# A change to a kernel

A Trainium2 kernel in raw Bass. Each change is traced through the code before it is run; then its result is given, and at the end why.

## The inputs

From the reference program:

~~~python
D_MODEL = 1024
BATCH = 1
SEQ = 256
DEPTH = 2
CHUNK = 64
CONV_CH = 512
CONV_WIDTH = 3
GLA_HEADS = 4
GLA_DK = 64
GLA_DV = 128
GLA_KW = GLA_HEADS * GLA_DK
GLA_VW = GLA_HEADS * GLA_DV
GATE_RANK = 16
GATE_NORMALIZER = 16.0
GATE_LOG_MIN = -1.0
MIX_WIDTH = CONV_CH + GLA_VW
IN_WIDTH = 3 * CONV_CH + 2 * GLA_KW + 2 * GLA_VW + GATE_RANK
IN_SPLITS = (
    CONV_CH,
    2 * CONV_CH,
    3 * CONV_CH,
    3 * CONV_CH + GLA_KW,
    3 * CONV_CH + 2 * GLA_KW,
    3 * CONV_CH + 2 * GLA_KW + GLA_VW,
    3 * CONV_CH + 2 * GLA_KW + 2 * GLA_VW,
)
D_FF = 2816
N_EXPERTS = 8
TOP_K = 2
D_FF_EXPERT = 2816
N_DENSE = (DEPTH + 1) // 2
N_MOE = DEPTH // 2
DEEPNORM_ALPHA = (2.0 * DEPTH) ** 0.25
DEEPNORM_BETA = (8.0 * DEPTH) ** -0.25
LN_EPS = 1e-5
RMS_EPS = 1e-6
N_A = DEPTH // 2
N_B = DEPTH - N_A
PLE_DIM = 256
FOX_HEADS = 16
FOX_HEAD_DIM = D_MODEL // FOX_HEADS
FOX_IN = 3 * D_MODEL + FOX_HEADS
FOX_GATE_BIAS = 3.0
MLA_HEADS = 16
QK_NOPE_DIM = 128
BLOCK_Q = 128
def setup_inputs(seed=0):
    out = dict(first_inputs(seed))
    for name, value in second_inputs(seed + 1).items():
        if name != "x":
            out[name + "_2"] = value
    return out
def setup_inputs(seed=0):
    import zlib
    import numpy as np
    out = dict(_drawn_inputs(seed))
    spreads = {}
    factors = {'gk_b': 8.0,
     'gla_norm_w': 5.828,
     'ple_b_gate_2': 8.0,
     'fox_b_f_2': 44.576,
     'mla_q_norm_2': 8.0,
     'kv_norm_2': 8.0}
    for name, (base, spread) in spreads.items():
        noise = np.random.default_rng([zlib.crc32(name.encode()), seed]).standard_normal(out[name].shape)
        drawn = base * np.exp(spread * noise) if base else spread * noise
        out[name] = __import__('jax').numpy.asarray(drawn.astype(out[name].dtype))
    for name, factor in factors.items():
        out[name] = (out[name] * factor).astype(out[name].dtype)
    return out
~~~

## The kernel

This version passes the check below. Parts that the changes do not touch are left out, as marked.

~~~python
from contextlib import ExitStack
from functools import partial
import numpy as np
import concourse.bass as bass
from concourse import mybir
F32 = mybir.dt.float32
F32R = mybir.dt.float32r
U32 = mybir.dt.uint32
ALU = mybir.AluOpType
ACT = mybir.ActivationFunctionType
AX = mybir.AxisListType
P = 128
S = 256
T = S // P
D = 1024
# ... lines 16 to 85 left out
def mixer_loads():
    order = [(4 * (c - 2) + 2 * h, 0, ("chunk", c, h)) for c in range(8) for h in range(2)]
    order += [(ADA_AT[i - 2] if i >= 2 else -4 + i, 1, ("ada", i, 0)) for i in range(len(ADA_AT))]
    return [load for _, _, load in sorted(order, key=lambda item: item[:2])]
# ... lines 90 to 95 left out
for _name, _w in (("ident", P), ("shift1", P), ("shift2", P), ("cross1", P), ("cross2", P), ("cum", P),
# ... lines 97 to 100 left out
NCONST = _col
def constants():
# ... lines 103 to 108 left out
    put("ident", j == i)
# ... lines 110 to 128 left out
class Tally:
    DELTA = {
        "start": dict(),
        "ada": dict(w=2),
        "mod": dict(src=2),
        "tr8": dict(tg=4),
        "gla": dict(g=12, w=6, dve=2, pool=2, lo=24, lin=18),
        "out1": dict(w=2, acc=2, lo=8, lin=4),
        "out2": dict(w=4, acc=2, lo=16, lin=12),
        "ln": dict(dve=2, pool=2, free=1, src=2, ln=1),
        "trs8": dict(tg=4, act=4),
        "trs16": dict(tg=8, act=8),
# ... lines 141 to 144 left out
        "fox": dict(g=12 + GROUPS, tg=GROUPS, w=6, act=2 + GROUPS, dve=2, acc=4, free=4, src=2, lo=24, lin=18),
        "mla": dict(g=24 + 24 + GROUPS, tg=2 + 4 + GROUPS, w=7, act=2 + GROUPS, dve=3, pool=2, acc=8, free=8, src=2),
        "ple": dict(g=4, tg=1, w=3, act=2, acc=2, lo=8, lin=6),
    }
    def __init__(self):
        self.g = self.tg = self.w = self.d = self.act = self.dve = 0
        self.pool = self.acc = self.free = self.src = self.ln = self.lo = self.lin = 0
    def after(self, kind):
        new = Tally()
        e = self.DELTA[kind]
        new.g, new.tg = self.g + e.get("g", 0), self.tg + e.get("tg", 0)
        new.w, new.d = self.w + e.get("w", 0), self.d + e.get("d", 0)
        new.act, new.dve = self.act + e.get("act", 0), self.dve + e.get("dve", 0)
        new.pool, new.acc = self.pool + e.get("pool", 0), self.acc + e.get("acc", 0)
        new.free, new.src = self.free + e.get("free", 0), self.src + e.get("src", 0)
        new.ln, new.lo = self.ln + e.get("ln", 0), self.lo + e.get("lo", 0)
        new.lin = self.lin + e.get("lin", 0)
        return new
def stages():
    plan = [("start", 0), ("ada", 0)]
    for l in range(DEPTH):
        plan += [("mod", 0), ("trs8", "src"), ("gla", l), ("trs8", "src"), ("out1", ("w_out", l)),
                 ("ln", ("mod", 2)), ("mod", 3), ("trs8", "src")]
        plan += [("ffn", "dense")] if l % 2 == 0 else [("router", 0), ("moe", 0)]
        plan += [("ln", ("mod", 5))]
        plan += [("ada", l + 1)] if l + 1 < DEPTH else []
    for i in range(DEPTH):
        if i:
            plan += [("tr8", "x"), ("kvdown", 0)]
        plan += [("trs8", "x"), ("ffn", ("ffn1", i)), ("ln", ("half", 0))]
        plan += [("tr8", "x"), ("mla", 0), ("trs16", "src"), ("out2", ("mla", 0))] if i else \
                [("trs8", "x"), ("fox", 0), ("trs8", "src"), ("out1", ("fox", 0))]
# ... lines 177 to 182 stand in the diff
    for kind, _ in plan:
        tallies.append(tallies[-1].after(kind))
    steps = [(kind, arg, t, plan[max(i - 1, 0)][0]) for i, ((kind, arg), t) in enumerate(zip(plan, tallies))]
    def woven(i):
        kinds = [plan[j][0] if j < len(plan) else None for j in range(i, i + 4)]
        if kinds[0] == "ln" and kinds[1] == "trs8":
            return i + 1
        if kinds[0] == "ln" and kinds[1:3] == ["mod", "trs8"]:
            return i + 2
        return None
    tied = {woven(i): i for i in range(len(plan)) if woven(i)}
    def late_half(i):
        return i in tied and plan[i + 1][0] in ("ffn", "ple")
    def split_early(i):
        kind, _, n, _ = steps[i + 1]
        if kind in ("gla", "fox", "out1", "out2", "ple", "ffn"):
            return kind, n
        return None, None
    with ExitStack() as ctx:
        def sb(name, cols, dt=F32, rows=P):
            return ctx.enter_context(nc.sbuf_tensor(name, [rows, cols], dt))
        def sem(name):
            return ctx.enter_context(nc.semaphore(name))
        G = ctx.enter_context(nc.psum_tensor("G", [P, 2, 512], F32))
        TB = ctx.enter_context(nc.psum_tensor("TB", [P, 2, 512], F32))
        A = ctx.enter_context(nc.psum_tensor("A", [P, 4, 512], F32))
# ... lines 209 to 213 left out
        con = sb("con", NCONST)
# ... lines 215 to 257 left out
        def C(name):
            a, b = CONST_COLS[name]
            return con[:, a:b]
        ident, ones = C("ident"), C("ones")
# ... lines 262 to 272 left out
        src = area(4096, T, D)
# ... lines 274 to 355 left out
        g_read = sem("g_read")
# ... lines 357 to 359 left out
        acc_free = sem("acc_free")
# ... lines 361 to 452 left out
        ada_spread = sem("ada_spread")
        ada_read = sem("ada_read")
# ... lines 455 to 471 left out
        def raw_piece(n, at):
            kind = PIECES[at][0]
            if kind == "down":
                j = DOWN_PIECES.index(at)
                return down[j // 2 % 2][:, (j % 2) * 1024:(j % 2 + 1) * 1024], moe_down_full[j % DOWN_RING], j, DOWN_RING
            j = UP_PIECES.index(at)
            return (wide[(n.w + j // 4) % RW][:, (j % 4) * 1024:(j % 4 + 1) * 1024], moe_full[j % WIDE_RING], j, WIDE_RING)
        def raw_loads(at):
# ... lines 480 to 482 left out
            j = same.index(at)
            loads = [16 * (2 if PIECES[b][0] == "both" else 1) for b in same[j % ring::ring]]
            return sum(loads[:j // ring + 1]), sum(loads)
        def linear_bank(c, b):
            return (TB if c % 2 else G)[:, b, :]
        def gla_bank(c, b):
            return (G if c % 2 else TB)[:, b, :]
        def ada_loads(l, i):
            return 10 * l + i // RD + 1
        def turn_order(i, groups, before):
            if before == "gla":
# ... lines 494 to 510 left out
        def _(sp):
# ... lines 512 to 520 left out
            def fill(view_k, kt, cols, freed_by):
# ... lines 522 to 538 left out
            def fill_ada(l):
# ... lines 540 to 552 left out
                if l == 0:
                    sp.dma_start(con[:, :], I["con"]).then_inc(s_con, 16)
# ... lines 555 to 574 left out
            for kind, arg, n, _ in steps:
                if kind == "ada":
                    fill_ada(arg)
                elif kind == "gla":
# ... lines 579 to 585 left out
                elif kind in ("out1", "out2"):
# ... lines 587 to 590 left out
                    for c in range(D // cols):
                        fill(v[:, :, c * cols:(c + 1) * cols], kt, cols, (lo_ready, n.lo + 4 * c + 4))
# ... lines 593 to 654 left out
                elif kind == "kvdown":
                    fill(kview(I["kv_w_down_2"]), KD, KVLORA + ROPE, (g_done, n.g + 2))
                elif kind == "fox":
                    v = kview(I["fox_w_in_2"][0])
                    for c in range(6):
                        fill(v[:, :, c * 512:(c + 1) * 512], KD, 512, (lo_ready, n.lo + 4 * c + 4))
                elif kind == "mla":
                    kv = I["kv_w_up_2"].rearrange("(k p) h d -> p k (h d)", p=P)
                    fill(kv[:, :, 0:2048], 2, 2048, (g_done, n.g + 12))
                    fill(kview(I["mla_w_dq_2"][0]), KD, QLORA, (dq_done, 2))
                    fill(kv[:, :, 2048:4096], 2, 2048, (g_done, n.g + 24))
                    v = I["mla_w_uq_2"][0].rearrange("(k p) h d -> p k (h d)", p=P)
                    cols = 4 * (NOPE + ROPE)
                    for c in range(4):
                        fill(v[:, :, c * cols:(c + 1) * cols], 3, cols, (g_done, n.g + 24 + 6 * c + 6))
                elif kind == "ple":
                    v = kview(I["ple_w_gate_2"][arg])
                    for c in range(2):
                        fill(v[:, :, c * 512:(c + 1) * 512], KD, 512, (lo_ready, n.lo + 4 * c + 4))
                    fill(kview(I["ple_w_proj_2"][arg]), 2, D, (acc_done, n.acc + 2))
            for t in range(T):
                sp.wait_ge(src_ready, tallies[-1].src - T + t + 1)
# ... lines 677 to 679 left out
        def _(pe):
# ... lines 681 to 691 left out
            def mm(o, lhsT, rhs, start, stop):
                return nc.tensor.matmul(o, lhsT, rhs, start=start, stop=stop, skip_group_check=True)
            def tok(t):
                return slice(t * P, (t + 1) * P)
            def project(g, t, aT, kt, rhs_of, cols):
                open_g(g)
                for k in range(kt):
                    last = mm(G[:, g % 2, 0:cols], aT[:, k, tok(t)], rhs_of(k), k == 0, k == kt - 1)
                return last.then_inc(g_done, 1)
            def project_T(g, lhs_of, aT, kt):
                open_g(g)
                for k in range(kt):
                    last = mm(G[:, g % 2, 0:S], lhs_of(k), aT[:, k, :], k == 0, k == kt - 1)
                return last.then_inc(g_done, 1)
            def transposes(tg, blocks):
                open_t(tg)
                for b, block_in in enumerate(blocks):
                    last = nc.tensor.transpose(TB[:, tg % 2, b * P:(b + 1) * P], block_in, ident)
                return last.then_inc(t_done, 1)
            def attention(n, g0, tg0, act0, scores_of, vcols):
                filled = [j for j, _, _ in bank_filled(vcols)]
                for i in range(GROUPS + 3):
# ... lines 714 to 724 left out
                    if i >= 3:
# ... lines 726 to 728 left out
                        if j == 0:
                            pe.wait_ge(acc_free, n.free)
                        if vcols == VH and t:
                            pe.wait_ge(acc_free, n.free + heads[0] // 4 + 1)
                        for k, h in enumerate(heads):
# ... lines 734 to 739 left out
                            for b in range(t + 1):
                                last = mm(o, pbT[:, j % 2, k * (t + 1) + b, :], v[:, b, h * vcols:(h + 1) * vcols],
                                          b == 0, b == t)
                        if j in filled:
                            last.then_inc(acc_done, 1)
            uhv = uh[:, :].rearrange("p (k s) -> p k s", k=KD)
            ulv = ul[:, :].rearrange("p (k s) -> p k s", k=KD)
            hthv = hth[:, :].rearrange("p (f s) -> p f s", f=2)
            htlv = htl[:, :].rearrange("p (f s) -> p f s", f=2)
            def mm3(o, a_hi, a_lo, b_hi, b_lo, start, stop):
# ... lines 750 to 756 stand in the diff
            def linear(n, chunks, act_hi, act_lo, kpp, open_chunk, out_of, done, per_bank, turned=(), second_half=None, between=None):
                for c in range(chunks):
                    for q in range(4):
                        pe.wait_ge(lo_ready, n.lo + 4 * c + q + 1)
                        if q == 0:
                            open_chunk(c)
                        hi = l_hi[q % 2][:, :].rearrange("p (k c) -> p k c", k=kpp)
                        lo = l_lo[q % 2][:, :].rearrange("p (k c) -> p k c", k=kpp)
                        if second_half and c == 0 and q < 2:
                            head_products(n, q, second_half, act_hi, act_lo, out_of)
# ... lines 767 to 810 left out
            def head_products(n, q, second_half, act_hi, act_lo, out_of):
# ... lines 812 to 822 left out
                second_half()
# ... lines 824 to 830 left out
            def run(n, units, walk, past, first_of, last_of, fresh_acc):
# ... lines 832 to 847 left out
                def down_product(j, c):
                    if j in first_of:
                        pe.wait_ge(acc_free, fresh_acc(j))
# ... lines 851 to 869 left out
                def turn(j, c):
# ... lines 871 to 873 left out
                    for f in range(2):
                        for t in range(T):
                            last = nc.tensor.transpose(TB[:, (n.tg + j) % 2, f * S + t * P:f * S + (t + 1) * P],
                                                       hid[:, 0, t, tok(f)], ident)
# ... lines 878 to 887 left out
            def run_dense(n, second_half):
# ... lines 889 to 912 left out
                def up_by_tile(j, c):
                    for t in range(T):
                        for q in range(4):
# ... lines 916 to 926 left out
                            if j == 0 and t == 0 and q == 2 and second_half:
                                second_half()
# ... lines 929 to 934 left out
                def down_product(j, c):
                    if j == 0:
                        pe.wait_ge(acc_free, n.free)
# ... lines 938 to 942 left out
                def turn(j, c):
# ... lines 944 to 946 left out
                    for f in range(2):
                        for t in range(T):
                            last = nc.tensor.transpose(TB[:, (n.tg + j) % 2, f * S + t * P:f * S + (t + 1) * P],
                                                       hid[:, 0, t, tok(f)], ident)
                    last.then_inc(t_done, 1)
                def turn_tile(t):
# ... lines 953 to 955 left out
                    for f in range(2):
                        last = nc.tensor.transpose(TB[:, tg % 2, f * S + t * P:f * S + (t + 1) * P], hid[:, 0, t, tok(f)],
                                                   ident)
# ... lines 959 to 987 left out
            def run_packed(n):
                def up_piece(p, kind, e, u, q, bank):
                    at = PIECE_AT[kind, e, u, q]
                    pe.wait_ge(lo_ready, n.lo + p * PAIR + at + 1)
                    for kk in range(2):
                        k = 2 * q + kk
                        row = e * 1024 + k * P
                        last = mm3(G[:, bank, :], uh[:, row:row + P], ul[:, row:row + P],
# ... lines 996 to 1012 left out
                def turn(p, e, u):
# ... lines 1014 to 1019 left out
                    for f in range(unit_chunks(u)):
                        last = nc.tensor.transpose(TB[:, unit % 2, tok(f)], gated[:, unit % 2, tok(f)], ident)
                    last.then_inc(moe_turned, 1)
                def turn_picks(p):
                    for e in range(2):
                        for t in range(T):
                            last = nc.tensor.transpose(TB[:, 1, tok(2 * e + t)],
                                                       pick[:, t * S + e * P:t * S + e * P + P].bitcast(F32), ident)
                    last.then_inc(moe_back_turned, 1)
                def slot_weights(p):
                    if p:
                        pe.wait_ge(moe_silu, p * 2 * UNITS - 1)
                    for e in range(2):
                        for t in range(T):
                            col = 2 * p + e
                            last = mm(G[:, 0, e:e + 1], pick[:, t * S + e * P:t * S + e * P + P].bitcast(F32),
                                      route[:, t, col:col + 1], t == 0, t == 1)
                    last.then_inc(moe_slot_sum, 1)
                def scatter(p, e, t, bank):
                    pe.wait_ge(moe_packed, 2 * p + e + 1)
                    pe.wait_ge(moe_packed_lo, 2 * p + e + 1)
                    if t and bank == 2 * e:
                        pe.wait_ge(moe_added, 2 * (2 * p + e) + 1)
                    for half in range(2):
                        cols = slice(half * 512, half * 512 + 512)
                        back = put_back[:, e * S + t * P:e * S + t * P + P]
                        mm(A[:, bank + half, :], back, packed_hi[:, cols], True, False)
                        last = mm(A[:, bank + half, :], back, packed_lo[:, cols], False, True)
                    last.then_inc(moe_scattered, 1)
                def gather(p, j):
# ... lines 1050 to 1053 left out
                    for half, evacuated, at in ((l_hi, moe_u_hi, 0), (l_lo, moe_u_lo, 1)):
                        if p or j:
                            pe.wait_ge(evacuated, 4 * p + j)
                        for cc in range(2):
                            for t in range(T):
                                last = mm(A[:, at, cc * S:(cc + 1) * S], half[t][:, tok(2 * j + cc)],
# ... lines 1060 to 1067 left out
                        pe.wait_ge(moe_u_lo, 4 * (p + 1))
                        pe.wait_ge(moe_slot_w, p + 1)
                    if unit:
                        pe.wait_ge(moe_silu, unit)
                    for q in range(4):
                        up_piece(p, "gate", e, u, q, 0)
                def ups(p, e, u):
                    unit = p * 2 * UNITS + e * UNITS + u
                    if unit:
                        pe.wait_ge(moe_product, unit)
# ... lines 1078 to 1083 stand in the diff
                    gather(0, j)
                for p in range(PAIRS):
                    for e in range(2):
                        for u in range(UNITS - 1):
                            gates(p, e, u)
                            before = unit_before(e, u)
                            if before:
                                turn(p, *before)
                            if u in (1, 2) and (p or e):
                                scatter(*((p, 0) if e else (p - 1, 1)), u - 1, 0 if e else 2)
# ... lines 1094 to 1116 left out
            def run_all(n, i):
# ... lines 1118 to 1141 left out
                def turn(e, u):
                    pe.wait_ge(moe_product, i * (2 * UNITS) + (e * UNITS + u + 1))
                    for f in range(unit_chunks(u)):
                        for t in range(T):
                            last = nc.tensor.transpose(TB[:, f // 2, (f % 2) * S + t * P:(f % 2) * S + t * P + P],
                                                       gated[:, t, tok(f)], ident)
# ... lines 1148 to 1165 left out
            def ada_product(row, k, bank):
                for j in range(4):
                    last = mm(bank[32 * j:32 * j + 32, :], condT[:, k:k + 1].to_broadcast([P, 32]),
                              row[:, j * 512:(j + 1) * 512], k == 0, k == KD - 1)
                last.then_inc(ada_used, 1)
            def ada_mini(l, i, k, bank):
                pe.wait_ge(mini_full[i % RD], 16 * ada_loads(l, i))
                ada_product(down[i % RD][:, :], k, bank)
            def ada_spread_rows(group, banks, js=range(4)):
                pe.wait_ge(ada_rows_ready, group + 1)
                for j in js:
# ... lines 1177 to 1180 left out
                    mm(banks[j % len(banks)], ones[32 * j:32 * j + 1, :], ada_rows[32 * j:32 * j + 1, :], True, True) \
# ... lines 1182 to 1192 left out
            second_half = None
            for index, (kind, arg, n, before) in enumerate(steps):
                if kind == "ada":
                    pe.wait_ge(g_read, n.g) if n.g else None
                    if arg == 0:
                        pe.wait_ge(s_c, 16)
                        pe.wait_ge(one_ready, 1)
                        for k in range(KD):
                            last = mm(TB[:, 0, k:k + 1], c_row[:, tok(k)], one, True, True)
                        last.then_inc(c_turned, 1)
                        pe.wait_ge(cond_ready, 1)
                    for k in range(KD):
                        if k in GROUP_0_WIDE:
                            h = GROUP_0_WIDE.index(k)
                            w = n.w + h // 2
                            pe.wait_ge((wide_full, wide_full2)[h % 2][w % RW], NEED_WIDE * (w // RW + 1))
                            ada_product(wide[w % RW][:, h % 2 * ADA_COLS:(h % 2 + 1) * ADA_COLS], k, G[:, 0, :])
                        else:
                            ada_mini(arg, GROUP_0_DOWN.index(k), k, G[:, 0, :])
                    pe.wait_ge(s_con, 16)
                    ada_spread_rows(3 * arg, (G[:, 1, :], G[:, 0, :]))
# ... lines 1214 to 1220 stand in the diff
                elif kind in ("trs8", "trs16"):
                    pe.wait_ge(t_evac, n.tg)
                    groups = 4 if kind == "trs16" else 2
# ... lines 1224 to 1232 stand in the diff
                        for t in range(T):
                            pe.wait_ge(g_read, n.g - 1 + t)
                            transposes(n.tg + T + t, [src[:, t, tok(k)] for k in range(4)])
# ... lines 1236 to 1250 stand in the diff
                        pe.wait_ge(gla_low_lo, arg + 1)
                        for k in range(KD):
                            cols = slice(k * RANK, (k + 1) * RANK)
                            last = mm3(A[0:RANK, 0, 0:S], low_hi[:, cols], low_lo[:, cols], uhv[:, k, :], ulv[:, k, :],
                                       k == 0, k == KD - 1)
                        last.then_inc(gla_low, 1)
                    def logits():
                        pe.wait_ge(s_gla, 64 * (arg + 1))
                        pe.wait_ge(gla_low_T, arg + 1)
                        for t in range(T):
                            o = A[:, 1, t * KW:(t + 1) * KW]
                            mm(o, ones[0:1, :], gkb[0:1, :], True, False)
                            last = mm(o, glowT[0:RANK, tok(t)], gkw2[0:RANK, :], False, True)
                        last.then_inc(gla_logit, 1)
                    def decay_sums():
                        pe.wait_ge(gla_gk, arg + 1)
                        for t in range(T):
                            for a in range(2):
                                last = mm(A[:, 0, t * 4 + a * 2:t * 4 + a * 2 + 2], gk[:, t, tok(a)], C("chunks"), True, True)
                        last.then_inc(gla_dec, 1)
                    def running_sums(t):
                        if t:
                            pe.wait_ge(gla_dec_ready, arg + 1)
                        bank = A[:, 1 - t, :]
                        mm(bank[:, 0:KW], C("cum"), gk[:, t, :], True, True)
                        mm(bank[:, KW:2 * KW], C("suffix"), gk[:, t, :], True, True).then_inc(gla_cum, 1)
                    def turn_q_k():
                        pe.wait_ge(gla_scaled, T * (arg + 1))
                        for bank in range(2):
                            for j in range(2 * T):
                                a, t = divmod(j, T)
                                block = kinv[:, t, tok(a)] if bank else proj[:, t, C_Q + a * P:C_Q + (a + 1) * P]
                                last = nc.tensor.transpose(A[:, bank, tok(j)], block, ident)
                            last.then_inc(gla_turned, 1)
                    def scores():
                        pe.wait_ge(gla_turns, 2 * (arg + 1))
                        for f in range(2):
                            r = slice(DK * f, DK * f + DK)
                            for j in range(2 * T):
                                a, t = divmod(j, T)
                                last = mm(A[:, f, tok(j)], gkT[r, a, tok(t)], gqT[r, a, tok(t)], True, True)
                            last.then_inc(gla_scores, 1)
                    def chunk_state(c):
# ... lines 1294 to 1299 left out
                        for a in range(2):
                            last = mm(A[:, c % 2, a * KW:(a + 1) * KW], proj[r, t, C_K + a * P:C_K + (a + 1) * P],
                                      proj[r, t, C_V + a * KW:C_V + (a + 1) * KW], True, True)
                        last.then_inc(gla_kv, 1)
                    def heads_out(t):
                        pe.wait_ge(gla_state, 2 * arg + t + 1)
                        bank = A[:, 1 - t, :]
                        for h in range(HEADS):
                            mm(bank[:, tok(h)], stm[:, h % 2, T * (h // 2) + t, :],
                               proj[:, t, C_V + h * DV:C_V + (h + 1) * DV], h == 0, False)
                        for f in range(2):
                            c = 2 * t + f
                            if c:
                                q = slice(CHUNK * f, CHUNK * f + CHUNK)
                                for a in range(2):
                                    last = mm(bank[q, a * KW:(a + 1) * KW],
# ... lines 1316 to 1318 left out
                    def conv_sum(t):
# ... lines 1320 to 1322 left out
                        mm(o, C("shift1"), z1[:, t, :], True, False)
                        if t:
                            mm(o, C("cross1"), z1[:, t - 1, :], False, False)
                            mm(o, C("cross2"), proj[:, t - 1, C_H:C_H + CONV], False, False)
                        mm(o, C("shift2"), proj[:, t, C_H:C_H + CONV], False, True).then_inc(gla_conv, 1)
                    def between(c, q):
                        p = 4 * c + q
                        if p in ADA_AT:
                            i = ADA_AT.index(p)
# ... lines 1332 to 1358 left out
                    if n.free:
                        pe.wait_ge(acc_free, n.free)
                    low_product()
                    linear(n, 6, uhv, ulv, 2, open_banks(n), gla_bank, g_done, True, between=between)
                elif kind in ("out1", "out2"):
                    pe.wait_ge(t_evac, n.tg)
                    pe.wait_ge(acc_free, n.free)
# ... lines 1366 to 1377 left out
                elif kind == "ffn":
                    run_dense(n, second_half)
                elif kind == "moe":
# ... lines 1381 to 1386 left out
                    with pe.Else():
                        pe.wait_ge(acc_free, n.free)
# ... lines 1389 to 1391 left out
                elif kind == "router":
# ... lines 1393 to 1401 left out
                    for t in range(T):
                        last = nc.tensor.transpose(G[:, (n.g + 1) % 2, t * EXPERTS:(t + 1) * EXPERTS], logit_T[:, tok(t)],
                                                   ident[0:EXPERTS, 0:EXPERTS])
                    last.then_inc(g_done, 1)
                    pe.wait_ge(dve_ready, n.dve + 2)
                    for t in range(T):
                        g = n.g + 2 + t
                        open_g(g)
                        last = mm(G[:, g % 2, 0:EXPERTS], C("tri"), member[:, t, :], True, t == 0)
                        if t:
                            mm(G[:, g % 2, 0:EXPERTS], ones, member[:, 0, :], False, True)
                            mm(G[:, g % 2, EXPERTS:2 * EXPERTS], ones, member[:, 0, :], True, False)
                            last = mm(G[:, g % 2, EXPERTS:2 * EXPERTS], ones, member[:, 1, :], False, True)
                        last.then_inc(g_done, 1)
                elif kind == "kvdown":
                    pe.wait_ge(t_evac, n.tg)
                    wide_ready(n.w)
# ... lines 1419 to 1424 stand in the diff
                elif kind == "fox":
                    pe.wait_ge(t_evac, n.tg)
                    def gate_products(c, q):
                        if (c, q) == (1, 3):
                            pe.wait_ge(gate_lo_ready, 1)
                            pe.wait_ge(s_attn, 64)
                            pe.wait_ge(acc_free, n.free)
                            for t in range(T):
                                o = A[:, t, 0:FOX_H]
                                mm(o, ones[0:1, :], bfrow[0:1, :], True, False)
# ... lines 1435 to 1439 left out
                        if (c, q) == (3, 3):
                            pe.wait_ge(dve_ready, n.dve + 2)
                            for t in range(T):
                                o = A[0:FOX_H, 2, tok(t)]
                                last = mm(o, fls[:, t, :], C("tri"), True, t == 0)
                                if t:
                                    last = mm(o, fls[:, 0, :], ones, False, True)
# ... lines 1447 to 1451 left out
                    def fox_scores(o, t, h):
                        mm(o, fqT[:, h // 2, tok(t)], fkz[:, h, 0:P * (t + 1)], True, False)
                        return mm(o, ident[:, h:h + 1].to_broadcast([P, P]), ncT[:, 0:P * (t + 1)], False, True)
                    attention(n, n.g + 12, n.tg, n.act + 2, fox_scores, FOX_D)
                elif kind == "mla":
# ... lines 1457 to 1459 left out
                    pe.wait_ge(acc_free, n.free)
                    for t in range(T):
                        for k in range(KD):
                            last = mm(A[:, t, 0:QLORA], uT[:, k, tok(t)], wv[:, k, :], k == 0, k == KD - 1)
# ... lines 1464 to 1484 left out
                    def mla_scores(o, t, h):
                        mm(o, qnT[:, h, tok(t)], knT[:, h, 0:P * (t + 1)], True, False)
                        return mm(o, qrT[:, h // 2, tok(t)], krz[:, h % 2, 0:P * (t + 1)], False, True)
                    attention(n, n.g + 48, n.tg + 6, n.act + 2, mla_scores, VH)
                elif kind == "ple":
                    linear(n, 2, uhv, ulv, 2, open_banks(n), linear_bank, g_done, True, second_half=second_half)
# ... lines 1491 to 1494 left out
                    pe.wait_ge(acc_free, n.free)
                    wide_ready(n.w + 2)
                    wv = slot(n.w + 2, 2, D)
                    for t in range(T):
                        for half in range(2):
                            for k in range(2):
                                last = mm(A[:, 2 * t + half, :], pT[:, k, tok(t)],
# ... lines 1502 to 1504 left out
        def _(act):
# ... lines 1506 to 1512 left out
            def evac(tg, dst, cols=4 * P, rows=P, func=ACT.Copy, scale=1.0):
                act.wait_ge(t_done, tg + 1)
                nc.scalar.activation(flat(dst), TB[0:rows, tg % 2, 0:cols], func, scale=scale).then_inc(t_evac, 1)
# ... lines 1516 to 1554 left out
            def gather_rows(group, bank):
# ... lines 1556 to 1558 left out
                nc.scalar.activation(ada_rows[:, :], bank, ACT.Copy).then_inc(ada_rows_ready, 1)
# ... lines 1560 to 1586 left out
            def run_packed(n):
                def round_piece(p, at):
                    raw, full, _, _ = raw_piece(n, at)
# ... lines 1590 to 1592 left out
                def silu(p, e, u, bank, cols):
# ... lines 1594 to 1596 left out
                    nc.scalar.activation(sg[:, 0:cols], G[:, bank, 0:cols], ACT.Silu).then_inc(moe_silu, 1)
                def turned(p, e, u):
# ... lines 1599 to 1601 left out
                    nc.scalar.activation(hth[:, 0:cols], TB[:, unit % 2, 0:cols], ACT.Copy).then_inc(moe_hi, 1)
                def back(p):
# ... lines 1604 to 1606 left out
                    nc.scalar.activation(put_back[:, :], TB[:, 1, :], ACT.Copy) \
# ... lines 1608 to 1653 left out
            def run_all(n, i):
                def round_piece(at):
                    raw, full, _, _ = raw_piece(n, at)
# ... lines 1657 to 1673 left out
                def turned(e, u):
                    act.wait_ge(moe_turned, i * (2 * UNITS) + (e * UNITS + u + 1))
                    for b in range(unit_chunks(u) // 2):
                        last = nc.scalar.activation(all_hi[:, b * 512:(b + 1) * 512], TB[:, b, :], ACT.Copy)
# ... lines 1678 to 1686 left out
            def run_dense(n):
# ... lines 1688 to 1691 left out
                def turned(j, c):
                    act.wait_ge(t_done, c + (n.tg + 1))
                    nc.scalar.activation(hth[:, :], TB[:, (n.tg + j) % 2, :], ACT.Copy).then_inc(act_ready, 1)
                def turned_tile(t):
# ... lines 1696 to 1698 left out
                    nc.scalar.activation(hth[:, :].rearrange("p (f s) -> p f s", f=2)[at],
                                         TB[:, tg % 2, :].rearrange("p (f s) -> p f s", f=2)[at], ACT.Copy) \
# ... lines 1701 to 1738 left out
            for index, (kind, arg, n, before) in enumerate(steps):
                if kind == "start":
                    act.wait_ge(c_turned, 1)
                    nc.scalar.activation(condT, TB[:, 0, 0:KD], ACT.Silu).then_inc(cond_ready, 1)
# ... lines 1743 to 1746 left out
                elif kind in ("trs8", "trs16"):
                    next_kind, m = split_early(index)
# ... lines 1749 to 1753 left out
                    groups = 4 if kind == "trs16" else 2
                    dst = (yh if kind == "trs16" else uh)[:, :].rearrange("p (k s) -> p k s", k=4 * groups)
                    for i in range(T * groups):
                        t, j = turn_order(i, groups, before)
                        act.wait_ge(t_done, n.tg + i + 1)
                        nc.scalar.activation(dst[:, 4 * j:4 * j + 4, t * P:(t + 1) * P],
                                             TB[:, (n.tg + i) % 2, :].rearrange("p (k s) -> p k s", k=4), ACT.Copy) \
# ... lines 1761 to 1774 left out
                elif kind == "tr8":
                    if plan[index + 1][0] == "mla":
                        kv_read(n, 0)
                    for i in range(2 * T):
                        t, j = divmod(i, 2)
                        act.wait_ge(t_done, n.tg + i + 1)
                        nc.scalar.activation(uT[:, 4 * j:4 * j + 4, t * P:(t + 1) * P],
                                             TB[:, (n.tg + i) % 2, :].rearrange("p (k s) -> p k s", k=4), ACT.Copy) \
                            .then_inc(t_evac, 1)
                elif kind == "gla":
# ... lines 1785 to 1790 left out
                    def exponentials(t):
                        act.wait_ge(gla_cum, T * arg + t + 1)
                        bank = A[:, 1 - t, :]
                        nc.scalar.activation(e3[:, t, 0:2 * KW], bank, ACT.Exp)
                        nc.scalar.activation(e3[:, t, 2 * KW:3 * KW], bank[:, 0:KW], ACT.Exp, scale=-1.0).then_inc(gla_exp, 1)
# ... lines 1796 to 1803 left out
                    for p in range(2, 24):
# ... lines 1805 to 1813 left out
                        if p == 9:
                            for bank, dst in enumerate((gqT, gkT)):
                                act.wait_ge(gla_turned, 2 * arg + bank + 1)
                                nc.scalar.activation(flat(dst), A[:, bank, :], ACT.Copy).then_inc(gla_turns, 1)
# ... lines 1818 to 1842 left out
                elif kind == "router":
                    act.wait_ge(src_ready, n.src)
                    for t in range(T):
                        nc.scalar.activation(l_hi[t][:, :], src[:, t, :], ACT.Copy).then_inc(moe_src_hi, 1)
# ... lines 1847 to 1892 left out
        def _(pool):
# ... lines 1894 to 1917 left out
            def root(dve, width):
                a = CONST_COLS["minushalf"][0]
                for t in range(T):
                    pool.wait_ge(dve_ready, dve + t + 1)
                    nc.gpsimd.tensor_tensor(rstd[:, t, 0:width], ve[:, t, 0:width], con[:, a:a + width],
# ... lines 1923 to 1935 left out
            for index, (kind, arg, n, _) in enumerate(steps):
                if kind == "gla":
# ... lines 1938 to 1940 left out
                elif kind == "ln":
                    root(n.dve, 1)
                    pool.wait_ge(src_ready, n.src + (4 if (woven(index) or 0) == index + 2 else 2))
# ... lines 1944 to 1960 left out
        def _(dve):
# ... lines 1962 to 1990 left out
            def attention(n, g0, tg0, max0, fox):
                banks = bank_filled(FOX_D if fox else VH)
                mask = con[:, CONST_COLS["open"][0]:CONST_COLS["causal"][1]]
                for i in range(GROUPS + 4):
                    if i < GROUPS:
# ... lines 1996 to 2001 left out
                        bank = G[:, (g0 + i) % 2].rearrange("p (h s) -> p h s", h=len(heads))
                        shut = (mask if t else C("causal")).unsqueeze(1).to_broadcast([P, len(heads), cols])
                        if fox:
                            V.tensor_tensor(part, bank, shut, ALU.add).then_inc(g_read, 1)
# ... lines 2006 to 2014 left out
                dve.wait_ge(acc_free, n.free + len(banks))
            def weighted(n, at, t, b, fox):
# ... lines 2017 to 2020 left out
                V.tensor_tensor((src if fox else src2)[:, t, b * 512:(b + 1) * 512].rearrange("p (h d) -> p h d", h=size),
                                A[:, 2 * t + b if fox else b, :].rearrange("p (h d) -> p h d", h=size),
                                rinv[:, t, heads].unsqueeze(2).to_broadcast([P, size, width]), ALU.mult) \
                    .then_inc(acc_free, 1)
# ... lines 2025 to 2047 left out
            def resters(n, units, past, by_tile=False):
                def piece(j, c, q):
                    to = q
                    if q < 4:
                        raw = wide[(n.w + j) % RW][:, q * 1024:(q + 1) * 1024]
                        count = up_pieces(c, q)
                    else:
                        raw = down[(n.d + j) % RD][:, (q - 4) * 1024:(q - 3) * 1024]
                        count = down_pieces(c, q - 4, units)
                        if by_tile and j == units - 1:
                            to = q - 4
                    dve.wait_ge(hi_ready, past * 6 + count + n.lo)
                    V.tensor_tensor(w_lo[to][:, :], raw, w_hi[to][:, :].bitcast(F32), ALU.subtract).then_inc(lo_ready, 1)
                return piece
            def run_packed(n):
# ... lines 2063 to 2077 left out
                def add(p, e, t, bank):
                    first = p == 0 and e == 0
# ... lines 2080 to 2250 left out
            def modulate(t, row):
                link(V.scalar_tensor_tensor(out=src[:, t, :], in0=mod[:, row + 1, :], scalar=1.0, in1=x[:, t, :],
                                            op0=ALU.add, op1=ALU.mult))
                V.tensor_tensor(src[:, t, :], src[:, t, :], mod[:, row, :], ALU.add).then_inc(src_ready, 1)
# ... lines 2255 to 2290 left out
            def woven_norm(index, arg, n, before):
# ... lines 2292 to 2299 left out
                if before == "moe":
                    dve.wait_ge(acc_free, n.free)
# ... lines 2302 to 2308 left out
                if row is not None:
                    dve.wait_ge(src_ready, n.src + 1)
# ... lines 2311 to 2320 left out
                V.tensor_copy(nmax[0:1, 0:1], mv[0:1, 0, 0:1]).then_inc(acc_free, 1)
# ... lines 2322 to 2326 left out
                if row is not None:
                    dve.wait_ge(src_ready, n.src + 3)
# ... lines 2329 to 2331 left out
                dve.wait_ge(src_ready, n.src + 2 * step)
            for index, (kind, arg, n, before) in enumerate(steps):
# ... lines 2334 to 2472 left out
                elif kind == "ln":
                    for t in range(T):
# ... lines 2475 to 2477 left out
                        if t:
                            V.tensor_copy(nmax[0:1, 0:1], mv[0:1, 0, 0:1]).then_inc(acc_free, 1)
# ... lines 2480 to 2482 left out
                    dve.wait_ge(src_ready, n.src + 2)
# ... lines 2484 to 2641 left out
def kernel(**inputs):
# ... lines 2643 to 2646 left out
    for name in NAMES:
        a = np.ascontiguousarray(inputs[name])
        arrays[f"in_{name}"] = a
        aps[name] = nc.dram_tensor(f"in_{name}", a.shape, mybir.dt.from_np(a.dtype), kind="ExternalInput").ap()
    arrays["in_con"] = constants()
    aps["con"] = nc.dram_tensor("in_con", (P, NCONST), F32, kind="ExternalInput").ap()
# ... lines 2653 to 2656 left out
~~~

## The check

Each version is built for the chip and then run in the instruction-level simulator with its race detector on. The run must end, and the outputs must be finite and agree with the reference within bounds. A version can fail by a data race, a semaphore race, a deadlock, NaN or inf, wrong values, a read of memory that it has not written, or a refusal by the build. The simulator fills memory that was never written with NaN and refuses most reads of bytes that still belong to an earlier tile.

## Change 1, to the kernel above

~~~diff
--- before.py
+++ after.py
@@ -177,6 +177,9 @@
         plan += [("ln", ("plain", 0)), ("trs8", "x"), ("ffn", ("ffn2", i)), ("ln", ("half", 0)),
                  ("trs8", "x"), ("ple", i), ("ln", ("gate", 0))]
     return plan
+CLOCK_FILL = {3: (2, 0, 0), 5: (3, 0, 2), 9: (7, 4, 0), 14: (2, 0, 0), 16: (3, 0, 2), 20: (4, 12, 0), 24: (12, 6, 0),
+              27: (4, 6, 0), 29: (0, 0, 1), 32: (4, 0, 0), 35: (4, 0, 0), 38: (4, 6, 0), 40: (0, 0, 3), 48: (3, 0, 2),
+              51: (4, 0, 0)}
 def build(nc, I, out):
     plan = stages()
     tallies = [Tally()]
@@ -750,7 +753,11 @@
                 mm(o, a_hi, b_hi, start, False)
                 mm(o, a_hi, b_lo, False, False)
                 return mm(o, a_lo, b_hi, False, stop)
-            def half_turn(tg, t, ready, view):
+            def keep_clock(count, bank, cols=512):
+                for _ in range(count):
+                    mm(bank[:, 0:cols], ident, con[:, 0:cols], True, True)
+            def half_turn(tg, t, ready, view, fill):
+                keep_clock(fill, G[:, 1, :])
                 pe.wait_ge(src_ready, ready)
                 for j in range(2):
                     transposes(tg + 2 * t + j, [view[:, t, tok(4 * j + k)] for k in range(4)])
@@ -1078,6 +1085,7 @@
                     for q in range(4):
                         up_piece(p, "up", e, u, q, 1)
                 pe.wait_ge(acc_free, n.free)
+                keep_clock(6, A[:, 3, :])
                 pe.wait_ge(moe_src_hi, T)
                 pe.wait_ge(moe_src_lo, T)
                 for j in range(4):
@@ -1214,7 +1222,10 @@
                 elif kind == "tr8":
                     if plan[index + 1][0] == "mla":
                         kv_up(n, 0)
+                    fill = CLOCK_FILL.get(index, (0, 0, 0))
+                    pe.wait_ge(g_read, n.g)
                     for t in range(T):
+                        keep_clock(fill[t], G[:, 1, :])
                         pe.wait_ge(src_ready, n.src - T + t + 1)
                         for j in range(2):
                             transposes(n.tg + 2 * t + j, [x[:, t, tok(4 * j + k)] for k in range(4)])
@@ -1224,9 +1235,11 @@
                     view = x if arg == "x" else (src if kind == "trs8" else src2)
                     first = n.src - (2 if before == "mod" and index in tied else 1)
                     second_half = None
+                    fill = CLOCK_FILL.get(index, (0, 0, 0))
                     if before == "gla":
                         layer = plan[index - 1][1]
                         pe.wait_ge(g_read, n.g - 2)
+                        keep_clock(fill[0], TB[:, (n.tg + 1) % 2, :])
                         for t in range(T):
                             pe.wait_ge(gla_y, T * layer + t + 1)
                             transposes(n.tg + t, [src[:, t, tok(4 + k)] for k in range(4)])
@@ -1236,15 +1249,23 @@
                         pe.wait_ge(gla_conv_read, T * (layer + 1))
                         pe.wait_ge(ada_read, 4 * (3 * layer + 2))
                         pe.wait_ge(ada_rows_ready, 3 * layer + 3)
+                        keep_clock(fill[2], G[:, 1, :])
                         continue
+                    if n.g:
+                        pe.wait_ge(g_read, n.g)
                     if late_half(index):
-                        half_turn(n.tg, 0, first, view)
-                        second_half = partial(half_turn, n.tg, 1, n.src, view)
+                        half_turn(n.tg, 0, first, view, fill[0])
+                        keep_clock(fill[2], G[:, 1, :])
+                        second_half = partial(half_turn, n.tg, 1, n.src, view, fill[1])
                         continue
                     for t in range(T):
+                        keep_clock(fill[t], G[:, 1, :])
                         pe.wait_ge(src_ready, n.src if t else first)
                         for j in range(groups):
+                            if kind == "trs16" and (t or j):
+                                keep_clock(2, G[:, 1, :], 256)
                             transposes(n.tg + groups * t + j, [view[:, t, tok(4 * j + k)] for k in range(4)])
+                    keep_clock(fill[2], G[:, 1, :])
                 elif kind == "gla":
                     pe.wait_ge(t_evac, n.tg)
                     def low_product():
@@ -1419,6 +1440,8 @@
                     wv = slot(n.w, KD, KVLORA + ROPE)
                     for t in range(T):
                         project(n.g + t, t, uT, KD, lambda k: wv[:, k, :], KVLORA + ROPE)
+                    pe.wait_ge(acc_free, n.free)
+                    keep_clock(5, A[:, 3, :])
                     pe.wait_ge(dve_ready, n.dve + 3)
                     transposes(n.tg, [ckv[:, t, tok(k)] for k in range(2) for t in range(T)])
                     transposes(n.tg + 1, [krd[:, t, :] for t in range(T)])
~~~

### Trace

1. Hunks in diff order.
- `CLOCK_FILL`: a table of plan index to three filler counts.
- `keep_clock`: fp32 matmuls, `ident` by `con[:, 0:cols]`, start and stop True, no increment. `half_turn` gains `fill` and writes `G[:, 1, :]` before its `src_ready` wait.
- `run_packed`: 6 fillers into `A[:, 3, :]` after `acc_free`.
- `tr8`: new `g_read >= n.g`, then fillers in G bank 1.
- `trs8`/`trs16`: `fill`. In the gla branch, fillers go into `TB[:, (n.tg + 1) % 2, :]`, with a trailing group in G bank 1. Otherwise there is `if n.g: pe.wait_ge(g_read, n.g)`, fillers in G bank 1, and 256-column fillers for `trs16`.
- `kvdown`: new `acc_free >= n.free`, 5 fillers into A bank 3.

2. Plan indices by hand: 0 start, 1 ada, 2 mod, 3 trs8, 4 gla, 5 trs8, 6 out1, 7 ln, 8 mod, 9 trs8, 10 ffn, 11 ln, 12 ada, 13 mod, 14 trs8, 15 gla, 16 trs8, 17 out1, 18 ln, 19 mod, 20 trs8, 21 router, 22 moe, 23 ln, 24 trs8, 25 ffn, 26 ln, 27 trs8, 28 fox, 29 trs8. Then 32, 35 and 40 are trs8, 38 and 43 tr8, 39 kvdown, 44 mla, 45 trs16, 48 and 51 trs8. Every table key lands on a transpose step, and tuples have three entries, so `fill[t]` for t = 0, 1 is in range.

3. Are the operands legal and written? `ident` is [128, 128], the moving part is [128, 512] fp32, and the output is one 2 KiB bank. The constants include at least ident, shift1, shift2, cross1, cross2 and cum at 128 columns each, 768 in all, so 0:512 exists. `pe.wait_ge(s_con, 16)` stands in the ada branch at index 1, ahead of the first filler at index 3. Closed.

4. Do the new `g_read` waits hang? `n.g` is the count of all groups before the step, and the ada branch already waits `g_read` at `n.g`. At index 3, `n.g` is 0 and the wait is skipped. At 9 it is 12, the gla groups. At 45 it takes in the mla groups, whose reads DVE makes before it can produce `src2`. At 43, `kv_up(n, 0)` runs first, but the wait asks only for earlier groups and that index has no fill. No cycle is visible.

5. Index 5, gla branch: `n.tg` = 4, so the first three fillers go to TB bank 1. `g_read >= n.g - 2` = 10 of 12: chunks 0 to 4 are read, and `gla_bank` puts chunk 4 in TB, so TB holds nothing unread from `linear`. The trailing two go to G bank 1, which held chunk 5. The loop with `pe.wait_ge(g_read, n.g - 1 + t)` reaches `n.g` at t = 1 before them. Both writes are ordered.

6. Late halves: index 9 has fill[1] = 4 and index 24 has 6. These run inside `run_dense` at `j == 0 and t == 0 and q == 2`, between accumulating products of tile 0. Does tile 0 sit in G bank 1? A start matmul clears the written-bits of a whole bank on the quadrants it writes (Trainium skill, PSUM page), so that would destroy the partial sum. The bank expression is in left-out lines; at index 10 `n.g` is 12, even, so a parity-based choice would give bank 0. This stays open. The steps before ple, 35 and 51, have fill[1] = 0, so they raise nothing.

7. Index 3: what was last in G bank 1? The ada branch ends with `ada_spread_rows(3 * arg, (G[:, 1, :], G[:, 0, :]))`. With `banks[j % len(banks)]`: j = 0 to bank 1, j = 1 to bank 0, j = 2 to bank 1, j = 3 to bank 0. Each spread is a broadcast row for another engine to read, and those reads are counted by `ada_read`, four per group.

8. Which wait makes PE see the read of j = 2? The reuse wait inside the loop is left out. Two-bank rotation needs j = 2 to await read 0 and j = 3 to await read 1; neither need covers reads 2 and 3. The mod step prints no PE work. At index 3, `n.g` is 0, so no wait executes there. `late_half(3)` is false because no ln precedes it. The loop starts with `keep_clock(fill[0], G[:, 1, :])`, fill[0] = 2, and only afterwards `pe.wait_ge(src_ready, n.src if t else first)`.

9. Before the change the next PE write to G came after that `src_ready` wait. `modulate` reads `mod[:, row + 1, :]` and `mod[:, row, :]`, hence src_ready implied that all four spread banks had been consumed. The filler is hoisted above the only printed ordering. Two fp32 identity products can overwrite bank 1 while the j = 2 row is being read. The PSUM page says a TensorE write with another engine's access to one bank and quadrant raises a collision.

10. Index 14 repeats it: ada(1) spreads group 3 into the same banks, fill is (2, 0, 0), and `if n.g` does execute. But `"ada": dict(w=2)` adds nothing to g, so `g_read` says nothing about ada spreads. The gla branch, by contrast, explicitly waits `ada_read` at `4 * (3 * layer + 2)`.

11. Remaining places. In moe, A bank 3 is filled after `acc_free >= n.free`; later `down_product` starts each bank with True, so no filler value is accumulated. In kvdown, the added `acc_free` wait orders the A bank 3 fill after the earlier ln reads, and the following steps also start fresh. For `trs16`, the 256-column fillers follow `g_read >= n.g`. At index 24, G bank 1 was last read by moe products, and each `turn` waits `moe_product` for its unit. Nothing else stands out.

12. Weighing: the strongest suspicion is index 3, where PE writes G bank 1 with no printed wait on the j = 2 `ada_read`. It comes first in the program and repeats at 14. The residual doubt is the left-out part of `ada_spread_rows`, which might drain its readers. The dense late half is a second, weaker doubt. The forecast is a race on PSUM between the filler matmul and the reader of the spread row.

Verdict before the run: it fails with a data race (chance of passing: 36 in 100).

### Result

The version failed with a data race.

~~~text
PsumBankConflict: PSUM bank conflict (core 0): DVE READ(G) and the earlier PE WRITE(G) both use PSUM bank 1, partitions 0-31, and nothing orders them: the earlier instruction is PE instruction #46 and engine DVE is only synchronized with PE instructions through #43.
Prior Instruction I-1921 :  PE Matmult out=[dt.float32@G_set+512:[[1024, 128], [1, 512]]] in=[dt.float32@con_set:[[1690, 128], [1, 512]], dt.float32@con_set:[[1690, 128], [1, 128]]] start_tensor_calc=True stop_tensor_calc=True tile_size=(128, 128) tile_position=(0, 0) 
Current Instruction I-19628 : DVE TensorTensor wait:S[ada_spread]>=3 out=[dt.float32@arena_set+9216:[[24320, 128], [1, 512]]] in=[dt.float32@G_set+512:[[1024, 128], [1, 512]], dt.float32@arena_set+9216:[[24320, 128], [1, 512]]] op=AluOpType.add  update:S[ada_read]++1
~~~

## Trying a fix

Steps 7 to 10 found it: PE #46 is the filler in `G` bank 1, and the DVE add behind `ada_spread` 3 is the j = 2 read; synchronization reaches only #43. Fillers need `ada_read` through the latest issued spread, index 14 and later `mod` steps likewise.

~~~diff
--- before.py
+++ after.py
@@ -1180,7 +1180,9 @@
                 pe.wait_ge(mini_full[i % RD], 16 * ada_loads(l, i))
                 ada_product(down[i % RD][:, :], k, bank)
+            spread_counts = []
             def ada_spread_rows(group, banks, js=range(4)):
                 pe.wait_ge(ada_rows_ready, group + 1)
                 for j in js:
+                    spread_counts.append(4 * group + j + 1)
                     if len(banks) == 1:
                         pe.wait_ge(ada_read, 4 * group + j)
@@ -1254,4 +1256,6 @@
                     if n.g:
                         pe.wait_ge(g_read, n.g)
+                    if spread_counts:
+                        pe.wait_ge(ada_read, spread_counts[-1])
                     if late_half(index):
                         half_turn(n.tg, 0, first, view, fill[0])
~~~

At index 3 the wait asks for `ada_read` 4, at index 14 for 16, so the spread rows are read before the filler writes. The count names only spreads already issued by PE, so it asks for no later PE work. The wait would hang only if a left-out DVE read stood behind later PE products, which is unlikely. The larger risk is the bank of the late dense half, left open in step 6. Chance of passing: 77 in 100.

The patched version passed the check.

The run confirms that the patched version passes; it was not run on a chip. The patch cures the fault and keeps every filler. At index 3 it asks for read 4 although read 3 empties bank 1, so the fillers lose overlap with the j = 3 read. Index 14 was not tested alone, and that "later `mod` steps likewise" need the wait is a guess at left-out lines.

## Why change 1 failed

A TensorE write and a VectorE access to one PSUM bank and quadrant need ordering, by the message and the PSUM page. Before the change, the printed `src_ready` wait came before PE's next G write, and `modulate` raises it only after using the rows. By that page a run on a chip could go wrong too, through `PSUM_COLLISION` and wrong read data if the two accesses overlap in time; the filler could also replace the row before it is read.

The trace in hindsight. The forecast was right, and steps 7 to 9 decided it.

Step 8 rested on the left-out body of `ada_spread_rows`, and the result settles that it leaves this read unawaited. Step 10 names a second place, index 14; the patched version puts the `ada_read` wait there as well, and its failure was not run separately. Step 6 left the bank of the dense late half open: the patched version still fills G bank 1 there and its outputs agree with the reference, which speaks against a running sum of tile 0 in that bank, though the lines that choose the bank are left out. Step 4 gives all reads of the mla groups to DVE, but the ACT code calls `kv_read(n, 0)` ahead of mla, so some of them are probably made by ACT; its finding that the wait does not hang is borne out by the patched run. Step 11 partly guessed, with "the following steps also start fresh".

To carry over. When a matmul is placed ahead of an existing wait, list every earlier access by another engine to the PSUM bank and quadrants that it writes, and check that a wait still standing before the matmul orders it after that access. The wait may count the accesses themselves, as `ada_read` does, or a later event that implies them, as `src_ready` did before the change. Here `g_read` counted projection groups and not the spread-row reads, which `ada_read` counts.
